# A change to a kernel

A Trainium2 kernel in raw Bass. Each change is traced through the code before it is run; then its result is given, and at the end why.

## The inputs

From the reference program:

~~~python
D_MODEL = 2048
BATCH = 1
SEQ = 256
DEPTH = 1
POOL_WINDOWS = (2, 4, 8, 16)
POOL_GROUPS = 4
POOL_WIDTH = D_MODEL // 2
POOL_GROUP_DIM = POOL_WIDTH // POOL_GROUPS
GLA_HEADS = 4
GLA_KEY_DIM = D_MODEL // 2
GLA_VALUE_DIM = D_MODEL
GLA_HEAD_K = GLA_KEY_DIM // GLA_HEADS
GLA_HEAD_V = GLA_VALUE_DIM // GLA_HEADS
GLA_GATE_RANK = 16
GLA_GATE_TAU = 16.0
GLA_CHUNK = 64
D_FF = -(-8 * D_MODEL // (3 * 256)) * 256
N_BRANCHES = 2
EPS = 1e-6
IN_SIZES = (POOL_WIDTH, GLA_KEY_DIM, GLA_KEY_DIM, GLA_VALUE_DIM, GLA_GATE_RANK, GLA_VALUE_DIM, N_BRANCHES * D_MODEL)
D_IN = sum(IN_SIZES)
DEPTH_2 = 2
MEM_TOKENS = 256
ROPE_THETA = 10000.0
Q_BLOCK = 128
MLA_HEADS = D_MODEL // 256
QK_NOPE_DIM = 128
QK_ROPE_DIM = 64
QK_HEAD_DIM = QK_NOPE_DIM + QK_ROPE_DIM
V_HEAD_DIM = 128
Q_LORA_RANK = D_MODEL // 4
KV_LORA_RANK = D_MODEL // 8
MLA_WIDTH = MLA_HEADS * V_HEAD_DIM
CONV_WIDTH = D_MODEL // 4
CONV_K = 3
MEM_HEADS = 4
MEM_HEAD_DIM = D_MODEL // 16
def setup_inputs(seed=0):
    out = dict(first_inputs(seed))
    for name, value in second_inputs(seed + 1).items():
        if name != "x":
            out[name + "_2"] = value
    return out
def setup_inputs(seed=0):
    import zlib
    import numpy as np
    out = dict(_drawn_inputs(seed))
    spreads = {}
    factors = {'b_branch_gates': 8.0,
     'q_norm_g_2': 8.0,
     'kv_norm_g_2': 8.0,
     'mem_norm_g_2': 8.0,
     'post_norm_g_2': 3.627}
    for name, (base, spread) in spreads.items():
        noise = np.random.default_rng([zlib.crc32(name.encode()), seed]).standard_normal(out[name].shape)
        drawn = base * np.exp(spread * noise) if base else spread * noise
        out[name] = __import__('jax').numpy.asarray(drawn.astype(out[name].dtype))
    for name, factor in factors.items():
        out[name] = (out[name] * factor).astype(out[name].dtype)
    return out
~~~

## The kernel

This version passes the check below. Parts that the changes do not touch are left out, as marked.

~~~python
from contextlib import ExitStack
import numpy as np
import concourse.bass as bass
from concourse import mybir
F32 = mybir.dt.float32
F32R = mybir.dt.float32r
I32 = mybir.dt.int32
ACT = mybir.ActivationFunctionType
ALU = mybir.AluOpType
AX = mybir.AxisListType
T = 256
DM = 2048
EPS = 1e-6
NRAW, NSPLIT, AHEAD = 6, 4, 3
LAST, NLAST = "o13", 8
# ... lines 16 to 20 left out
TWO_PI = 6.283185307179586
# ... lines 22 to 35 left out
PARTS = ((0, 3), (3, 3), (6, 3), (9, 2))
# ... lines 37 to 67 left out
def weight_groups(a):
    k16 = range(16)
    out = []
    def add(name, act, w, c0, n=512, kts=k16, **more):
        out.append(Group(name, act, [(w[:, c0:c0 + n], n)], kts, **more))
# ... lines 73 to 81 left out
    for c in range(4):
# ... lines 83 to 85 left out
        add(f"yb{c}", "oT", a["w_branch_b"][0], 512 * c, ev=("d", 1))
    for c in range(4):
        add(f"wo{c}", "mixT", a["w_out"][0], 512 * c, ev=("a" if c == 3 else "d", 2))
    add("mk0", "memT", a["w_mk_2"][0], 0, gain="mem0", ev=("a", 2))
    add("mv0", "memT", a["w_mv_2"][0], 0, gain="mem0", ev=("a", 2))
    def gate_up(part):
        c0, n = PARTS[part]
        for c in range(c0, c0 + n):
            add(f"fg{c}", "x2T", a["w_ffn_gate"][0], 512 * c, ev=("a", 2))
            add(f"fu{c}", "x2T", a["w_ffn_up"][0], 512 * c)
    def down(part):
        c0, n = PARTS[part]
        rows = a["w_ffn_down"][0][c0 * 512:(c0 + n) * 512, :]
        for c in range(4):
            add(f"d{part}{c}", f"fT{part % 2}", rows, 512 * c, kts=range(4 * n), ev=("a", 1) if part == 0 else ("d", 2))
# ... lines 101 to 140 left out
class Plan:
    def __init__(self, groups):
        self.groups = groups
        self.g = {g.name: g for g in groups}
        self.first, self.end, self.evac, self.slabs, self.slab_at = {}, {}, {}, [], []
        self.split, self.loaded = [], []
        n, ev, ops, landed = 0, {"a": 0, "d": 0}, 0, [0] * NRAW
        for g in groups:
# ... lines 149 to 163 left out
            self.evac[g.name] = ev[g.ev[0]]
# ... lines 165 to 190 left out
ADDS, TURNS = (4, 6, 8, 11), 9
MEM_FROM, MEM_LOADS, MEM_SPLITS = ("d30", "o00"), ((-16, -15, 6, 10), (4, 5, 14, 20)), ((1, 5, 12, 16), (8, 12, 20, 26))
ROUNDS = ((56, 60, 63, 69), (70, 74, 77, 81), (96, 100, 103, 107), (118, 122, 125, 129), (140, 144, 147, 151),
          (158, 162, 165, 169))
# ... lines 195 to 201 stand in the diff
class Waits:
    def __init__(self, engine):
        self.engine, self.seen = engine, {}
    def wait_ge(self, sem, value):
        if self.seen.get(id(sem), 0) < value:
            self.seen[id(sem)] = value
            self.engine.wait_ge(sem, value)
class Memory:
    pass
def buffers(nc, ctx):
    m = Memory()
    base = 1152
    def at(name, shape, off, dt=F32):
        return nc.alloc_sbuf_tensor_at(name, shape, dt, offset=base + int(off * 1024))
# ... lines 216 to 219 left out
    m.pb = {i: ctx.enter_context(nc.psum_tensor(f"pb{i}", [128, 512], F32)) for i in (4, 5, 6, 7)}
# ... lines 221 to 262 left out
    m.mixT = halves("mixT", 16, RB, RB + 16)
# ... lines 264 to 274 left out
    m.memA = [halves("memA0", 8, RA, RA + 16), halves("memA1", 8, RA + 8, 208)]
    m.memB = [halves("memB0", 8, RC + 44, RC + 60), halves("memB1", 8, RC + 52, RC + 68)]
    m.memS = [[at(f"memS{n}{i}", [128, 4, T], o) for i, o in enumerate((first, 4.5))] for n, first in ((0, 196), (1, 208))]
    m.facc = at("facc", [128, 2, DM], RC + 16)
    m.FST = [at(f"fst{i}", [128, 2, 512], RC + 32 + 4 * i) for i in range(2)]
# ... lines 280 to 285 stand in the diff
    m.qT = [halves(f"qT{i}", 2, RC + 16 + 4 * i, RC + 18 + 4 * i) for i in range(2)]
    m.qTr = [halves(f"qTr{i}", 1, RC + 24 + 2 * i, RC + 25 + 2 * i) for i in range(2)]
    m.kT = [halves(f"kT{i}", 2, RC + 28 + 4 * i, RC + 30 + 4 * i) for i in range(2)]
    m.qmT = halves("qmT", 4, RC + 28, RC + 32)
    m.mkS = halves("mkS", 4, RC + 36, RC + 40)
# ... lines 291 to 307 left out
    m.acts = {"hT": m.hT, "paT": m.paT, "mixT": m.mixT, "memT": m.memT, "x2T": m.x2T, "fT0": m.fT[0], "fT1": m.fT[1],
# ... lines 309 to 343 left out
    return next(i for i, (_, end) in enumerate(PIECES) if k < end)
def ready(p, act, k, layer):
# ... lines 346 to 350 left out
    if act == "mixT":
        return "mix_l", k // 2 + 1
    if act in ("memT", "memA", "memB"):
        return "mem_l", k // 4 + 1 if act == "memT" else {"memA": 4, "memB": 20}[act] + k + 1
# ... lines 355 to 360 left out
def sync_program(nc, s, m, a, cst, cpool, gains, out, p):
# ... lines 362 to 377 left out
    def spread(dst, src):
        e.dma_start(dst[:, :], src.broadcast_to([128, DM])).then_inc(s["d_bc"], 16)
    def memory_again(n):
        for c in range(4):
            yield p.first[MEM_FROM[n]] + MEM_LOADS[n][c]
            if n:
                w.wait_ge(s["mm"], p.end["mv1"])
# ... lines 385 to 390 stand in the diff
        e.dma_start(m.poolM[:, :, :, :].rearrange("p a g t -> p (a g t)"), cpool).then_inc(s["d_pm"], 16)
        yield 13
        e.dma_start(m.wpool[:, :, :], a["w_pool"][0].rearrange("g (c p) d -> p (g c) d", p=128)).then_inc(s["d_wp"], 16)
        yield 30
# ... lines 395 to 401 left out
        for n in range(8):
# ... lines 403 to 406 left out
            else:
                yield p.end[f"g{'ab'[br]}{c - 1}"] + 2
                w.wait_ge(s["ev_d"], p.evac[f"g{'ab'[br]}{c - 1}"])
# ... lines 410 to 414 left out
        w.wait_ge(s["av_m"], 8)
        for h in range(2):
            e.dma_start(m.posi[:, h:h + 1], a["positions_2"][0:1, h * 128:(h + 1) * 128].rearrange("a p -> p a")
                        ).then_inc(s["d_pos"], 16)
        e.dma_start(m.invf[:, :], cst[:, C_INV:C_INV + 32]).then_inc(s["d_pos"], 16)
# ... lines 420 to 426 stand in the diff
            e.dma_start(m.X[:, :, part(c)], x_in[:, :, part(c)]).then_inc(s["d_x"], 16)
        yield p.end["d20"] + 1
        w.wait_ge(s["mm"], p.end["mv0"])
        spread(m.BC2, a["norm_ffn_post"])
# ... lines 431 to 455 left out
    for half in range(2):
        for c in range(4):
            w.wait_ge(s["xr"], 24 + 4 * half + c + 1)
            e.dma_start(o[:, half, part(c)], m.X[:, half, part(c)]).then_inc(s["d_out"], 16)
def gpsimd_program(nc, s, m, p):
# ... lines 461 to 469 left out
    def last_part(dst, bc, loads):
        w.wait_ge(s["d_bc"], loads)
        for half in range(2):
            e.tensor_tensor(dst[:, half, part(3)], dst[:, half, part(3)], bc[:, part(3)], ALU.mult).then_inc(s["scl"], 1)
# ... lines 474 to 481 left out
    w.wait_ge(s["ev_a"], p.evac["wo3"])
# ... lines 483 to 487 left out
    for l in range(2):
# ... lines 489 to 491 left out
        if l == 0:
            inverse_root("lay0")
            w.wait_ge(s["ev_a"], p.evac["o03"])
# ... lines 495 to 499 left out
def tensor_program(nc, s, m, p):
# ... lines 501 to 503 left out
    bank = {}
    def free(b):
        if b in bank:
            w.wait_ge(s[bank[b][0]], bank[b][1])
    def turn(b, j, src):
        w.wait_ge(s["d_id"], 16)
        for half in range(2):
            o = j * T + half * 128
            ins = e.transpose(pb[b][:, o:o + 128], src[half], ident[:, :])
        return ins
    def turn_pair(b, src, f0):
        for j in range(2):
            ins = turn(b, j, [src[:, half, (f0 + j) * 128:(f0 + j + 1) * 128] for half in range(2)])
        return ins
    def row_sums(at0, src, sem, value, done, stat):
        yield at0
        free(5)
        w.wait_ge(s["nh"], 2)
        w.wait_ge(s[sem], value)
        for half in range(2):
            ins = e.matmul(pb[5][:, half:half + 1], src[:, half * 128:half * 128 + 128], m.ones, start=True, stop=True)
        ins.then_inc(s[done], 1)
        bank[5] = ("st_v", RS[stat])
    def pool(c):
        for i in range(2):
            ft0 = 4 * c + 2 * i
            yield POOL[c] + i
            free(4 + i)
            w.wait_ge(s["ev_a"], p.evac[f"p{c}"])
            w.wait_ge(s["d_pm"], 16)
            for f in range(2):
# ... lines 535 to 537 left out
                ins = e.matmul(pb[4 + i][:, o + 128:o + T], late, win[:, 1, 128:T], start=False, stop=True,
                               skip_group_check=True)
            ins.then_inc(s["pool_m"], 1)
        for i in range(2):
# ... lines 542 to 545 left out
            for f in range(2):
                o, cols = pb[4 + i][:, f * T:(f + 1) * T], slice(f * 128, (f + 1) * 128)
                for h in range(2):
# ... lines 549 to 551 left out
                    ins = e.matmul(o, wh[:, cols], dl, start=False, stop=(h == 1))
            ins.then_inc(s["pool_m"], 1)
            bank[4 + i] = ("paT_l", 2 * j + 2)
    def decay():
        for i in range(4):
# ... lines 557 to 559 left out
            free(b)
            w.wait_ge(s["ev_d"], p.evac["g"])
# ... lines 562 to 564 left out
            bank[b] = ("la_d", 3 * i + 1)
    def qk_turns(h):
        for i in range(2):
            yield (p.end[f"qk{h}"] + 8 if h else QK0) + 2 * i
            free(6 + i)
            w.wait_ge(s["ev_a"], p.evac[f"qk{h}"])
            for j in range(2):
                cols = slice((2 * i + j) * 128, (2 * i + j + 1) * 128)
                blocks = [m.ring[h % 2][:, half, cols] for half in range(2)]
                ins = turn(6 + i, j, blocks[::-1] if i else blocks)
            ins.then_inc(s["qk_t"], 1)
            bank[6 + i] = ("qk_c", 2 * h + i + 1)
    def head(h):
        V, E = m.HV[h], m.E
        at0 = p.end[f"v{h}"]
        yield at0 + 2
        free(4)
        w.wait_ge(s["la_d"], 16)
        w.wait_ge(s["d_cm"], 32)
        for half in range(2):
            for ft in range(2):
                c0, o = h * 256 + ft * 128, half * 256 + ft * 128
                ins = e.matmul(pb[4][:, o:o + 128], m.la[:, half, c0:c0 + 128], m.cM[:, half * 128:half * 128 + 128],
                               start=True, stop=True)
        ins.then_inc(s["sc_m"], 1)
        bank[4] = ("g_c", 2 * h + 1)
        for i in range(2):
            yield at0 + 22 + i
            free(4 + i)
            w.wait_ge(s["e_m"], 16 * h + 16)
            for j in range(4):
                for ft in range(2):
                    ins = e.matmul(pb[4 + i][:, j * 128:j * 128 + 128], E[:, 4 * i + j, 0, ft, :], E[:, 4 * i + j, 1, ft, :],
                                   start=(ft == 0), stop=(ft == 1))
            ins.then_inc(s["lev_m"], 1)
            bank[4 + i] = ("at_d", 9 * h + 1 + 2 * i)
        yield at0 + 31
        w.wait_ge(s["at_d"], 9 * h + 9)
        w.wait_ge(s["ev_d"], p.evac[f"v{h}"])
        for half, of in ((0, ((0, 0),)), (1, ((2, 0), (1, 1)))):
            for i, (block, rows) in enumerate(of):
                for n, (x, y) in enumerate(((0, 0), (0, 1), (1, 0))):
                    ins = e.matmul(pb[4 + half][:, :], m.ATS[x][:, block, :], V[y][:, rows, :], start=(i == 0 and n == 0),
                                   stop=(block < 2 and n == 2))
            ins.then_inc(s["av_m"], 1)
        bank[4], bank[5] = ("on_d", 2 * h + 1), ("on_d", 2 * h + 2)
        for i in range(2):
            yield at0 + 36 + i
            free(6 + i)
# ... lines 614 to 620 stand in the diff
            w.wait_ge(s["mix_d"], c + 1)
            turn_pair(6 + i, m.ring[2 * (c % 2)], 2 * i).then_inc(s["mix_t"], 1)
            bank[6 + i] = ("mix_l", 2 * c + i + 1)
    def mk_turns(l):
        for i in range(2):
            yield p.end[f"mk{l}"] + (2, 9)[l] + 2 * i
            free(6 + i)
            w.wait_ge(s["ev_a"], p.evac[f"mk{l}"])
            turn_pair(6 + i, m.MST[l], 2 * i).then_inc(s["mk_t"], 1)
            bank[6 + i] = ("mk_c", 2 * l + i + 1)
    def residual_turns(r, ats):
        for i in range(8):
            yield ats[i]
            b, c = 6 + i % 2, i // 2
            free(b)
# ... lines 636 to 648 stand in the diff
            yield at0 + i
            free(6 + i)
            w.wait_ge(s["ev_a"], p.evac[f"{name}{l}"])
            if name == "kv":
                w.wait_ge(s["kv_s"], 2 * l + 2)
            turn_pair(6 + i, S, 2 * i).then_inc(s[f"{name}_t"], 1)
            bank[6 + i] = (f"{name}_l", (l * n + i + 1) * 2)
    def attention(l, r, which):
        idx = 2 * (6 * l + r)
        if which == 0:
            j = r % 2
            for ln in range(2):
                free(4 + ln)
            if r < 2:
                w.wait_ge(s["qm_l"], 2 * l + r + 1)
                w.wait_ge(s["mk_l"], l + 1)
                w.wait_ge(s["ev_a"], p.evac[f"mv{l}"])
                for ln in range(2):
                    h = 2 * r + ln
                    for qh in range(2):
# ... lines 669 to 671 left out
                        ins = e.matmul(o, m.qmT[1][:, h, qs], m.mkS[0][:, h, :], start=False, stop=True)
                    ins.then_inc(s["sc"], 1)
            else:
# ... lines 675 to 677 left out
                w.wait_ge(s["ev_d"], p.evac[f"ukv{l}{r - 2}"])
                (qh_, ql_), (kh_, kl_) = m.qT[j], m.kT[j]
                for ln in range(2):
                    for qh in range(2):
# ... lines 682 to 686 left out
                        ins = e.matmul(o, m.qTr[j][ln][:, 0, qs], m.kpeT[1][:, 0, :], start=False, stop=True)
                    ins.then_inc(s["sc"], 1)
        if which == 1:
            for ln in range(2):
                free(6 + ln)
                w.wait_ge(s["ex"], 2 * (idx + ln) + 2)
                for kk in range(2):
                    ins = turn(6 + ln, kk, [m.P[ln][:, qh, kk * 128:kk * 128 + 128] for qh in range(2)])
                ins.then_inc(s["pt_t"], 1)
                bank[6 + ln] = ("pt_c", idx + ln + 1)
        if which == 2:
            for ln in range(2):
                h = 2 * r + ln if r < 2 else 2 * (r - 2) + ln
                w.wait_ge(s["pt_c"], idx + ln + 1)
                for qh in range(2):
                    for kk in range(2):
                        v = m.mv[l][:, kk, h * 128:h * 128 + 128] if r < 2 else m.vt[:, kk, h, :]
                        ins = e.matmul(pb[4 + ln][:, qh * 128:qh * 128 + 128], m.PT[ln][:, kk, qh * 128:qh * 128 + 128], v,
                                       start=(kk == 0), stop=(kk == 1))
                ins.then_inc(s["pv"], 1)
                bank[4 + ln] = ("ys", 2 * (idx + ln) + 2)
        if which == 3:
            for ln in range(2):
                free(6 + ln)
                w.wait_ge(s["ys"], 2 * (idx + ln) + 2)
                turn(6 + ln, 0, [m.P[ln][:, qh, 0:128] for qh in range(2)]).then_inc(s["yt_t"], 1)
                bank[6 + ln] = ("y_l", idx + ln + 1)
    def uq_turn(l, j):
        S = m.S2[S2_OF[f"uq{j}"]]
        free(6)
        w.wait_ge(s["ev_a"], p.evac[f"uq{l}{j}"])
        for f in range(2):
            ins = turn(6, f, [S[:, half, f * 192:f * 192 + 128] for half in range(2)])
        ins.then_inc(s["uq_t"], 1)
        bank[6] = ("uq_l", 4 * l + j + 1)
    def uqr_turn(l, j):
        free(7)
        w.wait_ge(s["rp"], RP[f"uq{l}{j}"])
        turn(7, 0, [m.rope_o[:, half, :] for half in range(2)]).then_inc(s["uqr_t"], 1)
        bank[7] = ("uqr_l", 2 * (4 * l + j + 1))
    def layer(l):
# ... lines 728 to 731 left out
        free(7)
        w.wait_ge(s["rp"], RP[f"kv{l}"])
        turn(7, 0, [m.kpd[:, half, :] for half in range(2)]).then_inc(s["kp_t"], 1)
        bank[7] = ("kp_l", l + 1)
        for i in range(2):
            yield L + 50 + 2 * i
            free(6 + i)
            w.wait_ge(s["ev_a"], p.evac[f"qm{l}"])
            turn_pair(6 + i, m.S2[S2_OF["qm"]], 2 * i).then_inc(s["qm_t"], 1)
            bank[6 + i] = ("qm_l", 2 * l + i + 1)
# ... lines 742 to 765 left out
        for i in range(2):
            yield L + 171 + 2 * i
            free(6 + i)
            w.wait_ge(s["ev_d"], p.evac[f"xi{l}"])
            turn_pair(6 + i, m.S2[0], 2 * i).then_inc(s["u_t"], 1)
            bank[6 + i] = ("u_c", 2 * l + i + 1)
        for i in range(2):
            yield L + 186 + i
            free(6 + i)
            w.wait_ge(s["ev_d"], p.evac[f"gb{l}_"])
            turn_pair(6 + i, m.gates[2], 2 * i).then_inc(s["gb_t"], 1)
            bank[6 + i] = ("gbm", 2 * l + i + 1)
    def background():
        yield from row_sums(20, m.xsum, "xrd", 5, "xss", "x")
        yield from pool(0)
        yield from pool(1)
        yield from decay()
# ... lines 783 to 795 stand in the diff
                yield from mk_turns(1)
            yield from layer(l)
    w.wait_ge(s["warm"], 1)
    for _ in range(9):
        e.matmul(pb[4][:, :], m.warm[:, 0:128], m.warm[:, :], start=True, stop=True)
# ... lines 801 to 803 left out
    for i, g in enumerate(p.groups):
# ... lines 805 to 808 left out
        for k in g.kts:
# ... lines 810 to 813 left out
            if k == g.kts[0] and i >= 2:
                before = p.groups[i - 2]
                w.wait_ge(s[f"ev_{before.ev[0]}"], p.evac[before.name])
# ... lines 817 to 821 left out
            elif g.act in ("fT0", "fT1"):
                w.wait_ge(s["f_l"], 2 * PARTS[int(g.name[1])][0] + k // 2 + 1)
            else:
                sem, value = ready(p, g.act, k, layer_of)
                w.wait_ge(s[sem], value)
# ... lines 827 to 831 left out
            at0 = (n - p.slabs[j][2]) * g.n
            c = slice(at0, at0 + g.n)
            first, last = k == g.kts[0], k == g.kts[-1]
            if g.swap:
                o = acc[0:96, 0, 0:T]
                hs, ls = (x[:, 6 * at0:6 * at0 + 96] for x in (h, l))
                e.matmul(o, hs, ah[:, kk, :], start=first, stop=False)
                e.matmul(o, ls, ah[:, kk, :], start=False, stop=False)
                ins = e.matmul(o, hs, al[:, kk, :], start=False, stop=last)
            elif n == 0:
                for x, y, sem in ((ah, h, "hi"), (al, h, "hT_l"), (ah, l, "lo")):
                    w.wait_ge(s[sem], 1)
                    for half in range(2):
                        ins = e.matmul(acc[:, half, :], x[:, 0, half * 128:half * 128 + 128], y[:, c], start=(sem == "hi"),
                                       stop=False)
            elif g.name.startswith("ukv"):
                for b in range(2):
                    o, c = acc[:, 0, b * T:(b + 1) * T], slice(at0 + b * 128, at0 + b * 128 + 128)
# ... lines 850 to 852 left out
                c = slice(at0 + 256, at0 + 512)
                for half in range(2):
# ... lines 855 to 857 left out
                    ins = e.matmul(o, al[:, kk, t], h[:, c], start=False, stop=last, skip_group_check=True)
            else:
                for half in range(1 if g.name == LAST else 2):
# ... lines 861 to 864 left out
                    ins = e.matmul(o, al[:, kk, t], h[:, c], start=False, stop=last)
            if g.name != LAST:
                ins.then_inc(s["mm"], 1)
            elif last:
                ins.then_inc(s["half"], 1)
# ... lines 870 to 881 left out
def scalar_program(nc, s, m, xT, lead, p):
# ... lines 883 to 890 left out
    e.activation(m.first, m.ones, ACT.Copy).then_inc(s["sq0"], 1)
    def squares(src, into):
        n = 1
        for d in src.shape[1:]:
# ... lines 895 to 898 left out
        e.activation(m.junk[:, 0:n], src, ACT.Square, accum_out=into).then_inc(s["sq"], 1)
    def view(b, n=2):
        return m.pb[b][:, 0:n * T].rearrange("p (n t) -> p n t", t=T)
    def high_gain(b, dst, k0, gname, g0, sem):
        w.wait_ge(s["d_gain"], 16)
        for j in range(2):
            e.activation(dst[:, k0 + j, :], view(b)[:, j, :], ACT.Copy, scale=m.gcol(gname, g0 + j)).then_inc(s[sem], 1)
    def taken(i, name, dst, func=ACT.Copy, scale=None, n=512):
        acc = m.pm[p.groups.index(p.g[name]) % 2]
        w.wait_ge(s["mm"], p.end[name])
        for half in range(2):
            e.activation(dst[:, half, 0:n], acc[:, half, 0:n], func, scale=m.rs[scale][:, half:half + 1]
# ... lines 911 to 916 left out
    def out_last(name, dst):
        acc = m.pm[p.groups.index(p.g[name]) % 2]
        for half in range(2):
            e.activation(dst[:, half, part(3)], acc[:, half, :], ACT.Copy).then_inc(s["ev_a"], 1)
# ... lines 921 to 941 left out
        before = {"uq0": ("kv_t", l + 1), "uq1": ("qm_t", 2 * l + 2), "uq2": ("uq_t", 4 * l + 2),
                  "uq3": ("uq_t", 4 * l + 3)}[key]
# ... lines 944 to 998 left out
    def layer(l):
# ... lines 1000 to 1107 left out
        for i in range(2):
# ... lines 1109 to 1111 left out
            e.activation(m.uT[l][:, 2 * i:2 * i + 2, :], view(6 + i), ACT.Copy).then_inc(s["u_c"], 1)
        for i in range(2):
# ... lines 1114 to 1116 left out
            e.activation(m.yT[0][:, 8 + 2 * i:10 + 2 * i, :], m.cT[l][:, 2 * i:2 * i + 2, :], ACT.Copy
# ... lines 1118 to 1134 left out
    def background():
        for k in range(16):
            yield k - 1 if k < 2 else k // 2
            w.wait_ge(s[f"d_t{piece(k)}"], 16)
            e.activation(m.hT[0][:, k, :], m.xT[:, k, :], ACT.Copy, scale=m.lead[:, k:k + 1]).then_inc(s["hT_h"], 1)
# ... lines 1140 to 1142 left out
        def pooled(c):
            for i in range(2):
# ... lines 1145 to 1147 left out
                e.activation(m.dT[0][:, ft0:ft0 + 2, :], view(4 + i), ACT.Copy).then_inc(s["dT_h"], 1)
# ... lines 1149 to 1152 left out
        for i in range(2):
# ... lines 1154 to 1156 left out
            e.activation(m.wpS[0][:, 4 * i:4 * i + 4, :], m.wpool[:, 4 * i:4 * i + 4, :], ACT.Copy).then_inc(s["wp_h"], 1)
# ... lines 1158 to 1165 left out
        e.activation(m.wguS[:, :], m.wgu[:, :], ACT.Copy).then_inc(s["gu"], 1)
        yield p.end["g"]
        w.wait_ge(s["mm"], p.end["g"])
        e.activation(m.glrT[:, :], m.pm[0][0:96, 0, 0:T], ACT.Copy).then_inc(s["g_h"], 1)
# ... lines 1170 to 1174 left out
        for h in range(4):
            yield p.end[f"qk{h}"] if h else QK0 - 4
            if h >= 2:
                w.wait_ge(s["qk_t"], 2 * h - 2)
                w.wait_ge(s["dg"], 2 * h - 2)
# ... lines 1180 to 1185 left out
            for i in range(2):
# ... lines 1187 to 1190 left out
                e.activation((m.HQ, m.HK)[i][h][:, :, :, :].rearrange("p h f t -> p f h t"),
                             view(6 + i).rearrange("p f (h t) -> p f h t", h=2), ACT.Copy).then_inc(s["qk_c"], 1)
# ... lines 1193 to 1195 left out
            for half in range(2):
                e.activation(m.HV[h][0][:, half, :], acc[:, half, :], ACT.Copy, scale=m.rs["x"][:, half:half + 1]
                             ).then_inc(s["v_h"], 1)
            yield p.end[f"v{h}"] + 3
            w.wait_ge(s["sc_m"], h + 1)
            if h:
                w.wait_ge(s["sd"], 17 * h)
            G = m.pb[4][:, :].rearrange("p (h f t) -> p h f t", h=2, f=2)
            e.activation(m.G[:, 0:2, :, :], G, ACT.Copy).then_inc(s["g_c"], 1)
            w.wait_ge(s["g_c"], 2 * h + 1)
            e.activation(m.G[:, 2, :, :], m.G[:, 0, :, :], ACT.Copy).then_inc(s["g_c"], 1)
            for n, (l, _) in enumerate(WORKED):
                yield p.end[f"v{h}"] + 7 + n
                w.wait_ge(s["sd"], 17 * h + DIFFS[l or 7])
                X = m.E[:, l, 0:2, :, :] if l != 6 else m.E[:, l, 1:2, :, :]
                e.activation(X, X, ACT.Exp).then_inc(s["sc_e"], 1)
            yield p.end[f"r{h}"]
            if h >= 2:
                w.wait_ge(s["oT_t"], 2 * h - 2)
            taken(0, f"r{h}", m.ring[2 + h % 2], ACT.Silu, "x")
            yield p.end[f"v{h}"] + 27
            w.wait_ge(s["at_d"], 9 * h + 8)
            if h:
                w.wait_ge(s["av_m"], 2 * h)
            e.activation(m.ATS[0][:, :, :], m.AT[:, :, :], ACT.Copy).then_inc(s["a_h"], 1)
            yield p.end[f"v{h}"] + 32
            for half in range(2):
                w.wait_ge(s["av_m"], 2 * h + half + 1)
                squares(m.pb[4 + half][:, :], m.ssq[f"h{h}"][:, half:half + 1])
            for i in range(2):
                yield p.end[f"v{h}"] + 37 + i
                w.wait_ge(s["oT_t"], 2 * h + i + 1)
                high_gain(6 + i, m.oT[h][0], 2 * i, "gla", 2 * i, "oT_h")
        for c in range(4):
            for br in range(2):
                yield p.end[f"g{'ab'[br]}{c}"] + 2
                G = m.ring[2 * (c % 2) + br]
# ... lines 1233 to 1242 stand in the diff
                                 ).then_inc(s["rp_a"], 1)
        for c in range(2):
            yield p.end[f"wo{c}"]
            out_squares(f"wo{c}", "wo", c)
        for c in range(4):
# ... lines 1248 to 1250 left out
            e.activation(m.memT[0][:, 4 * c:4 * c + 4, :], m.memR[c][:, :, :], ACT.Copy).then_inc(s["mem_h"], 1)
# ... lines 1252 to 1264 left out
        for i in range(2):
            yield p.end["mk0"] + 3 + 2 * i
            w.wait_ge(s["mk_t"], i + 1)
            e.activation(m.mkT[0][:, 2 * i:2 * i + 2, :], view(6 + i), ACT.Copy).then_inc(s["mk_c"], 1)
# ... lines 1269 to 1271 left out
        yield p.end["mv0"]
        taken(0, "mv0", m.mv[0], scale="mem")
        for q, (c0, n) in enumerate(PARTS):
            for c in range(c0, c0 + n):
# ... lines 1276 to 1290 stand in the diff
                    acc = m.pm[p.groups.index(p.g[f"d0{c}"]) % 2]
                    w.wait_ge(s["mm"], p.end[f"d0{c}"])
                    w.wait_ge(s["xr"], 8)
                    e.activation(m.facc[:, :, part(c)], acc[:, :, :], ACT.Copy).then_inc(s["ev_a"], 1)
        for c in range(4):
            yield from memory_high(0, c)
            yield p.end[f"d3{c}"] + (c < 3)
            w.wait_ge(s["ev_d"], p.evac[f"d3{c}"])
# ... lines 1299 to 1305 left out
    for j, (g, kts, _) in enumerate(p.slabs):
# ... lines 1307 to 1314 left out
        elif j >= NSPLIT:
            w.wait_ge(s["mm"], p.slab_end(j - NSPLIT))
        if g.swap:
            e.activation(six(h, len(kts)), once(r, len(kts)), ACT.Copy).then_inc(s["hi"], 1)
        elif g.gain is None:
            n = len(kts) * g.n
            e.activation(h[:, 0:n], r[:, 0:n], ACT.Copy).then_inc(s["hi"], 1)
        else:
            for i, k in enumerate(kts):
                c = slice(i * g.n, (i + 1) * g.n)
                e.activation(h[:, c], r[:, c], ACT.Copy, scale=m.gcol(g.gain, k)).then_inc(s["hi"], 1)
    while due <= p.steps:
        due = next(bg, p.steps + 1)
def vector_program(nc, s, m, p):
    e = nc.vector
    w = Waits(e)
# ... lines 1331 to 1336 stand in the diff
                        ).then_inc(s[sem], 1)
    def low_gain(b, dst, k0, gname, g0, after, value, sem):
        w.wait_ge(s["d_gain"], 16)
        w.wait_ge(s[after], value)
        for j in range(2):
            e.scalar_tensor_tensor(dst[1][:, k0 + j, :], view(b)[:, j, :], m.gcol(gname, g0 + j),
                                   dst[0][:, k0 + j, :].bitcast(F32), ALU.mult, ALU.subtract).then_inc(s[sem], 1)
    def variance(name, width, squares, four=True):
        src = m.ssq[name]
        w.wait_ge(s["sq"], squares)
        if four:
            e.tensor_reduce(m.sum[name], src.rearrange("p (h c) -> p h c", h=2), AX.X, ALU.add).then_inc(s["st_r"], 1)
            red[0] += 1
            w.wait_ge(s["st_r"], red[0])
            src = m.sum[name]
        e.tensor_scalar(m.var[name], src, 1.0 / width, EPS, ALU.mult, ALU.add).then_inc(s["st_v"], 1)
    def squares_added(sq, out, sem, done, ats):
        yield ats[0]
        w.wait_ge(s[sem], 2)
        e.tensor_tensor(sq[:, 0:4, :], sq[:, 0:4, :], sq[:, 4:8, :], ALU.add).then_inc(s[done], 1)
        yield ats[1]
        w.wait_ge(s[sem], 4)
# ... lines 1359 to 1368 left out
    def token_variance(name, sem):
        w.wait_ge(s[sem], 1)
# ... lines 1371 to 1373 left out
    def scaled_out(name, dst, c, bc, loads, squares):
# ... lines 1375 to 1377 left out
        for half in range(2):
            e.tensor_tensor(dst[:, half, part(c)], acc[:, half, :], bc[:, part(c)], ALU.mult).then_inc(s["ev_d"], 1)
    def add(r, tag, src, cs):
        for half in range(2):
            e.scalar_tensor_tensor(m.X[:, half, cs], src[:, half, cs], m.rs[tag][:, half:half + 1], m.X[:, half, cs],
                                   ALU.mult, ALU.add).then_inc(s["xr"], 1)
    def last_halves():
        acc, src = banks(LAST), m.ssq["lay1"].rearrange("p (h c) -> p h c", h=2)
        w.wait_ge(s["sq"], SQ["o12"])
        e.tensor_reduce(m.sum["lay1"], src[:, :, 0:3], AX.X, ALU.add).then_inc(s["st_r"], 1)
# ... lines 1388 to 1391 left out
        for half in range(2):
# ... lines 1393 to 1396 left out
            e.tensor_tensor(m.WO2[:, half, part(3)], acc[:, half, :], m.BC3[:, part(3)], ALU.mult).then_inc(s["ev_d"], 1)
            w.wait_ge(s["rstd"], RS[f"lay1{half}"])
            w.wait_ge(s["ev_d"], p.evac[LAST] - 1 + half)
            for c in range(4):
                e.scalar_tensor_tensor(m.X[:, half, part(c)], m.WO2[:, half, part(c)], m.rs["lay1"][:, half:half + 1],
                                       m.X[:, half, part(c)], ALU.mult, ALU.add).then_inc(s["xr"], 1)
    def low_x(r, i, gname):
        dst = (m.x2T, m.xT3, m.xT3)[r]
        low_gain(6 + i % 2, dst, 2 * i, gname, 2 * i, "xt_h", 16 * r + 2 * i + 2, "xt_l")
    def residual(l, tag, src, before):
        r, F = l + 1, p.first[BETWEEN[l]]
        for c in range(4):
# ... lines 1409 to 1416 left out
            add(r, tag, src, part(c))
# ... lines 1418 to 1422 left out
    def memory_low(n, c):
# ... lines 1424 to 1430 left out
        for k in range(4):
            w.wait_ge(s["mem_h"], 16 * n + 4 + 4 * c + k + 1)
            e.scalar_tensor_tensor(piece[1][:, c % 2 * 4 + k, :], m.memS[n][c % 2][:, k, :], m.gcol("mem1", 4 * c + k),
                                   piece[0][:, c % 2 * 4 + k, :].bitcast(F32), ALU.mult, ALU.subtract
                                   ).then_inc(s["mem_l"], 1)
    def rope(src, dst, heads, first):
        x1, x2 = src
        d1, d2 = dst
# ... lines 1439 to 1442 left out
        w.wait_ge(s["rp_a"], 2)
        w.wait_ge(s["rp"], first)
        e.tensor_tensor(v[0], x1, cb, ALU.mult).then_inc(s["rp"], 1)
        e.tensor_tensor(v[1], x2, sb, ALU.mult).then_inc(s["rp"], 1)
        e.tensor_tensor(v[2], x2, cb, ALU.mult).then_inc(s["rp"], 1)
        e.tensor_tensor(v[3], x1, sb, ALU.mult).then_inc(s["rp"], 1)
        w.wait_ge(s["rp"], first + 2)
        e.tensor_tensor(d1, v[0], v[1], ALU.subtract).then_inc(s["rp"], 1)
        w.wait_ge(s["rp"], first + 4)
        e.tensor_tensor(d2, v[2], v[3], ALU.add).then_inc(s["rp"], 1)
    def rope_tables():
        n = [0]
        def step(fn, *args):
            if n[0]:
                w.wait_ge(s["rp"], n[0])
            fn(*args).then_inc(s["rp"], 1)
# ... lines 1459 to 1470 left out
        rest, src = TWO_PI, an
        for i, bits in enumerate((8, 18, 29, 48)):
            c = float(np.floor(rest * 2.0 ** bits + 0.5) / 2.0 ** bits) if bits < 48 else float(np.float32(rest))
            rest -= c
            for part_of in (qh, ql):
                step(e.scalar_tensor_tensor, r, part_of, -c, src, ALU.mult, ALU.add)
                src = r
# ... lines 1478 to 1526 left out
    def uq_rope(l, j):
        S = m.S2[S2_OF[f"uq{j}"]][:, :, 0:384].rearrange("p a (h d) -> p a h d", h=2)
# ... lines 1529 to 1533 left out
    def layer(l):
# ... lines 1535 to 1549 left out
        e.tensor_copy(m.kpd[:, :, 64:128], m.kpd[:, :, 0:64]).then_inc(s["rp"], 1)
# ... lines 1551 to 1603 left out
        for ft in range(4):
# ... lines 1605 to 1607 left out
            c0, c1, c2 = (m.gcol(f"conv{l}", 4 * i + ft) for i in range(3))
# ... lines 1609 to 1612 left out
            before, after = (strided(m.uT[l], ft * T + o, (d, 2), (1, 127)) for o, d in ((1, 127), (0, 129)))
# ... lines 1614 to 1652 left out
        e.scalar_tensor_tensor(D, R[:, :, 0:256], 1.0 / 16.0, R[:, :, 256:512], ALU.mult, ALU.mult).then_inc(s["dg"], 1)
        w.wait_ge(s["dg"], 2 * h + 1)
        e.tensor_reduce(m.diag, D, AX.X, ALU.add).then_inc(s["dg"], 1)
    def head(h):
        at0 = p.end[f"v{h}"]
        E, AT, G = m.E, m.AT, m.G
# ... lines 1659 to 1667 left out
        for n, (l, mm) in enumerate(WORKED):
# ... lines 1669 to 1672 left out
            if l == 7:
                end, middle = (G[:, b, :, c:c + 1].broadcast_to([128, 2, 64]) for b, c in ((0, 0), (1, 63)))
                e.tensor_tensor(E[:, 7, 0, :, 0:64], end, G[:, 0, :, 0:64], ALU.subtract).then_inc(s["sd"], 1)
                w.wait_ge(s["sd"], 17 * h + DIFFS[0])
                e.tensor_tensor(E[:, 7, 0, :, 64:128], E[:, 0, 0, :, 64:128], end, ALU.add).then_inc(s["sd"], 1)
                e.tensor_copy(E[:, 7, 1, :, 0:64], G[:, 1, :, 0:64]).then_inc(s["sd"], 1)
                e.tensor_tensor(E[:, 7, 1, :, 64:128], G[:, 1, :, 64:128], middle, ALU.add).then_inc(s["sd"], 1)
                continue
            if l != 6:
                to = strided(G, 256 + mm - 1, (257, 2), (2 * mm, 128 // mm), (0, mm))
                e.tensor_tensor(key_columns(E, l, mm), to, woven(G, 256, mm), ALU.subtract).then_inc(s["sd"], 1)
            if l == 0:
                e.tensor_copy(query_columns(E, l, mm), woven(G, 0, mm)).then_inc(s["sd"], 1)
            else:
                since = strided(G, mm, (255, 2), (2 * mm, 128 // mm), (0, mm))
                e.tensor_tensor(query_columns(E, l, mm), woven(G, 0, mm), since, ALU.subtract).then_inc(s["sd"], 1)
        for n, (l, mm) in enumerate(WORKED):
            if n % 2 == 0:
                yield at0 + 13 + n
            w.wait_ge(s["qk_c"], 2 * h + 2)
            w.wait_ge(s["sc_e"], 8 * h + n + 1)
# ... lines 1694 to 1699 left out
            if l == 6:
                e.tensor_copy(ke, keys).then_inc(s["e_m"], 1)
            else:
                e.tensor_tensor(ke, ke, keys, ALU.mult).then_inc(s["e_m"], 1)
            e.tensor_tensor(qe, qe, queries, ALU.mult).then_inc(s["e_m"], 1)
        n = 9 * h
        for i in range(2):
            yield at0 + 23 + i
            w.wait_ge(s["d_cm"], 32)
            w.wait_ge(s["lev_m"], 2 * h + i + 1)
            w.wait_ge(s["dg"], 2 * h + 2)
            if h:
                w.wait_ge(s["at_d"], n)
            k = (4, 3)[i]
            e.tensor_tensor(m.TMP[:, 4 * i:4 * i + k, :], m.pb[4 + i][:, 0:128 * k].rearrange("p (l t) -> p l t", l=k),
                            m.cMask[:, 512 * i:512 * i + 128 * k].rearrange("p (l t) -> p l t", l=k), ALU.mult
                            ).then_inc(s["at_d"], 1)
        if h:
            w.wait_ge(s["a_h"], h)
        e.tensor_scalar(AT[:, 2, :], m.pb[5][:, 384:512], 1.0 / 16.0, None, ALU.mult).then_inc(s["at_d"], 1)
        w.wait_ge(s["at_d"], n + 2)
        e.tensor_reduce(m.AC[:, :], m.TMP[:, :, :].rearrange("p l t -> p t l"), AX.X, ALU.add).then_inc(s["at_d"], 1)
        yield at0 + 25
        for half in range(2):
            w.wait_ge(s["at_d"], n + 4)
            e.tensor_tensor(AT[:, half, :], m.AC[:, :], m.cM[:, 256 + 128 * half:384 + 128 * half], ALU.mult
                            ).then_inc(s["at_d"], 1)
            w.wait_ge(s["at_d"], n + 5 + 2 * half)
            e.scalar_tensor_tensor(AT[:, half, :], m.ident[:, :], m.diag[:, half:half + 1], AT[:, half, :], ALU.mult, ALU.add
                                   ).then_inc(s["at_d"], 1)
        yield at0 + 28
        w.wait_ge(s["a_h"], h + 1)
        if h:
            w.wait_ge(s["av_m"], 2 * h)
        e.tensor_tensor(m.ATS[1][:, :, :], AT[:, :, :], m.ATS[0][:, :, :].bitcast(F32), ALU.subtract).then_inc(s["at_d"], 1)
        R = m.ring[2 + h % 2]
        for half in range(2):
            yield at0 + 32 + half
# ... lines 1738 to 1741 left out
            w.wait_ge(s["ev_a"], p.evac[f"r{h}"])
            e.scalar_tensor_tensor(R[:, half, :], m.pb[4 + half][:, :], m.rs[f"h{h}"][:, half:half + 1], R[:, half, :],
                                   ALU.mult, ALU.mult).then_inc(s["on_d"], 1)
        for i in range(2):
            yield at0 + 37 + i
            low_gain(6 + i, m.oT[h], 2 * i, "gla", 2 * i, "oT_h", 4 * h + 2 * i + 2, "oT_l")
    def pooled(c):
        for i in range(2):
            ft0, j = 4 * c + 2 * i, 2 * c + i
            yield POOL[c] + 1 + i
            low(4 + i, m.dT, ft0, 2, "dT_h", j + 1, "dT")
# ... lines 1753 to 1756 left out
    def decay():
# ... lines 1758 to 1770 left out
        for i in range(4):
# ... lines 1772 to 1774 left out
            e.tensor_tensor(lo, lo, m.latmp[:, i, :], ALU.subtract).then_inc(s["la_d"], 1)
    def background():
        w.wait_ge(s["d_t0"], 16)
        for k in range(16):
            yield k - 1 if k < 2 else k // 2
            w.wait_ge(s["hT_h"], k + 1)
            e.scalar_tensor_tensor(m.hT[1][:, k, :], m.xT[:, k, :], m.lead[:, k:k + 1], m.hT[0][:, k, :].bitcast(F32),
                                   ALU.mult, ALU.subtract).then_inc(s["hT_l"], 1)
# ... lines 1783 to 1785 left out
        for i in range(2):
            yield POOL[0] - 3 + i
            w.wait_ge(s["wp_h"], i + 1)
            e.tensor_tensor(m.wpS[1][:, 4 * i:4 * i + 4, :], m.wpool[:, 4 * i:4 * i + 4, :],
                            m.wpS[0][:, 4 * i:4 * i + 4, :].bitcast(F32), ALU.subtract).then_inc(s["wp_l"], 1)
# ... lines 1791 to 1793 left out
        e.tensor_tensor(m.wguS[32:64, :], m.wgu[32:64, :], m.wguS[32:64, :].bitcast(F32), ALU.subtract).then_inc(s["gu"], 1)
        yield p.end["g"] + 1
        w.wait_ge(s["g_h"], 1)
        e.tensor_tensor(m.glrT[64:96, :], m.pm[0][64:96, 0, 0:T], m.glrT[64:96, :].bitcast(F32), ALU.subtract
                        ).then_inc(s["ev_d"], 1)
# ... lines 1799 to 1803 left out
        for c in range(4):
            for br in range(2):
                name = f"g{'ab'[br]}{c}"
                yield p.end[name]
                acc, G = banks(name), m.ring[2 * (c % 2) + br]
                w.wait_ge(s["mm"], p.end[name])
# ... lines 1810 to 1817 stand in the diff
            for br in range(2):
                name = f"y{'ab'[br]}{c}"
                yield p.end[name]
                acc, G = banks(name), m.ring[2 * (c % 2) + br]
                w.wait_ge(s["mm"], p.end[name])
                w.wait_ge(s["sig"], 2 * c + br + 1)
                e.tensor_tensor(G[:, :, :], acc[:, :, :], G[:, :, :], ALU.mult).then_inc(s["ev_d"], 1)
            yield p.end[f"yb{c}"] + 1
            G0, G1 = m.ring[2 * (c % 2)], m.ring[2 * (c % 2) + 1]
            w.wait_ge(s["ev_d"], p.evac[f"yb{c}"])
# ... lines 1828 to 1836 stand in the diff
            if c == 1:
                for i in range(4):
                    yield 501 + 2 * i
                    w.wait_ge(s["mem_h"], i + 1)
                    e.tensor_tensor(m.memT[1][:, 4 * i:4 * i + 4, :], m.memR[i][:, :, :],
                                    m.memT[0][:, 4 * i:4 * i + 4, :].bitcast(F32), ALU.subtract).then_inc(s["mem_l"], 1)
# ... lines 1843 to 1848 left out
        for c in range(4):
# ... lines 1850 to 1852 left out
            w.wait_ge(s["ev_d"], p.evac["wo2"])
# ... lines 1854 to 1861 left out
        for q, (c0, n) in enumerate(PARTS):
            for c in range(c0, c0 + n):
                yield p.end[f"fu{c}"]
                acc, S = banks(f"fu{c}"), m.FST[c % 2]
                w.wait_ge(s["mm"], p.end[f"fu{c}"])
                w.wait_ge(s["ev_a"], p.evac[f"fg{c}"])
# ... lines 1868 to 1876 stand in the diff
                    if d == 3:
                        yield from memory_low(0, c)
                    yield p.end[name]
                    acc = banks(name)
                    w.wait_ge(s["mm"], p.end[name])
                    if d == 1:
                        w.wait_ge(s["ev_a"], p.evac[f"d0{c}"])
                    else:
                        w.wait_ge(s["ev_d"], p.evac[f"d{d - 1}{c}"])
                    for half in range(2):
                        e.tensor_tensor(m.facc[:, half, part(c)], acc[:, half, :], m.facc[:, half, part(c)], ALU.add
                                        ).then_inc(s["ev_d"], 1)
# ... lines 1889 to 1898 left out
        yield from residual(1, "lay0", m.WO2, ("ev_d", p.evac["o02"]))
# ... lines 1900 to 1904 left out
    for j, (g, kts, _) in enumerate(p.slabs):
# ... lines 1906 to 1911 left out
        if g.swap:
            e.tensor_tensor(six(l, len(kts)), once(r, len(kts)), six(h, len(kts)).bitcast(F32), ALU.subtract
                            ).then_inc(s["lo"], 1)
        elif g.gain is None:
            n = len(kts) * g.n
            e.tensor_tensor(l[:, 0:n], r[:, 0:n], h[:, 0:n].bitcast(F32), ALU.subtract).then_inc(s["lo"], 1)
        else:
            w.wait_ge(s["d_gain"], 16)
            for i, k in enumerate(kts):
                c = slice(i * g.n, (i + 1) * g.n)
                e.scalar_tensor_tensor(l[:, c], r[:, c], m.gcol(g.gain, k), h[:, c].bitcast(F32), ALU.mult, ALU.subtract
# ... lines 1923 to 1980 left out
~~~

## The check

Each version is built for the chip and then run in the instruction-level simulator with its race detector on. The run must end, and the outputs must be finite and agree with the reference within bounds. A version can fail by a data race, a semaphore race, a deadlock, NaN or inf, wrong values, a read of memory that it has not written, or a refusal by the build. The simulator fills memory that was never written with NaN and refuses most reads of bytes that still belong to an earlier tile.

## Change 1, to the kernel above

~~~diff
--- before.py
+++ after.py
@@ -195,7 +195,7 @@
 UQ_N, UQ_R = (71, 91, 113, 135), (79, 95, 117, 139)
 S2_OF = {"ql": 0, "kv": 1, "qm": 0, "uq0": 1, "uq1": 0, "uq2": 0, "uq3": 0, "gc": 0}
 SEMAPHORES = """mm hi lo ev_a ev_d nh sq st_r st_v rstd scl sq0 warm xsq xrd xss msq mrd mss hT_h hT_l pool_m wp_h wp_l dT_h dT paT_h paT_l gu g_h la_m la_d la_a qk_t
-qk_c sc_m g_c sd sc_e e_m lev_m dg v_h at_d a_h av_m on_d oT_t oT_h oT_l sig mix_d mix_t mix_h mix_l mem_h mem_l rp rp_a xr xt_t
+qk_c sc_m g_c sd sc_e e_m lev_m dg v_h at_d a_h av_m on_d oT_t oT_h oT_l sig mix_d mx_r mix_t mix_h mix_l mem_h mem_l rp rp_a xr xt_t
 xt_h xt_l mk_t mk_c f_t f_h f_l fs_d sc mx ex rl pt_t pt_c pv ys yt_t y_h y_l ql_t ql_h ql_l kv_t kv_h kv_l kp_t kp_c qm_t
 qm_c qm_l mk_h mk_l kp_l uq_t uq_c uq_l uqr_t uqr_c uqr_l kv_s uk_c u_t u_c cv_d gb_t gbm c_h c_l half d_id d_t0 d_t1 d_t2 d_t3 d_t4 d_t5 d_t6 d_gain d_pm d_wp d_wgu d_bg
 d_cm d_bi0 d_bi1 d_bc d_pos d_m0 d_m1 d_m2 d_m3 d_x d_out""".split() + [f"raw{i}" for i in range(NRAW)]
@@ -280,6 +280,7 @@
     m.fT = [halves("fT0", 12, RA, RA + 12), halves("fT1", 12, RC + 40, RC + 52)]
     m.BC2 = at("BC2", [128, DM], RA + 24)
     m.xT3 = halves("xT3", 16, RB, RB + 16)
+    m.turned = at("turned", [128, 4, T], 4.5)
     m.yT = halves("yT", 16, RA, RA + 16)
     m.qlT = halves("qlT", 4, RA + 8, RA + 24)
     m.kvT = halves("kvT", 2, RA + 6, RA + 22)
@@ -385,6 +386,8 @@
                 w.wait_ge(s["yt_t"], 12)
             if c >= 2:
                 w.wait_ge(s["mem_l"], 16 * n + 4 + 4 * (c - 1))
+            elif n == 0 and c == 1:
+                w.wait_ge(s["f_l"], 22)
             e.dma_start(m.memS[n][c % 2][:, :, :], a["memT"][:, 4 * c:4 * c + 4, :]).then_inc(s[f"d_m{c}"], 16)
     def background():
         yield 9
@@ -420,7 +423,7 @@
         for c in range(4):
             yield 483 + 3 * c
             w.wait_ge(s["mm"], p.end["yb3"])
-            w.wait_ge(s["mix_t"], 8)
+            w.wait_ge(s["mix_t"], 2)
             e.dma_start(m.memR[c][:, :, :], a["memT"][:, 4 * c:4 * c + 4, :]).then_inc(s[f"d_m{c}"], 16)
         for c in range(4):
             yield 495 + 3 * c
@@ -614,7 +617,8 @@
             w.wait_ge(s["on_d"], 2 * h + 2)
             turn_pair(6 + i, m.ring[2 + h % 2], 2 * i).then_inc(s["oT_t"], 1)
             bank[6 + i] = ("oT_l", 4 * h + 2 * i + 2)
-    def mix_turns(c):
+    def mix_turns():
+        c = 3
         for i in range(2):
             yield p.end[f"yb{c}"] + 5 + i
             free(6 + i)
@@ -636,13 +640,6 @@
             w.wait_ge(s["xr"], 8 * r + 2 * c + 2)
             turn_pair(b, m.X, 2 * i).then_inc(s["xt_t"], 1)
             bank[b] = ("xt_l", 16 * r + 2 * i + 2)
-    def ffn_turns(c):
-        for i in range(2):
-            yield p.end[f"fu{c}"] + 3 + i
-            free(6 + i)
-            w.wait_ge(s["ev_d"], p.evac[f"fu{c}"])
-            turn_pair(6 + i, m.FST[c % 2], 2 * i).then_inc(s["f_t"], 1)
-            bank[6 + i] = ("f_l", 2 * c + i + 1)
     def lat_turns(l, name, n, at0):
         S = m.S2[S2_OF[name]]
         for i in range(n):
@@ -783,13 +780,10 @@
         for h in range(4):
             yield from qk_turns(h)
             yield from head(h)
-        for c in range(4):
-            yield from mix_turns(c)
+        yield from mix_turns()
         yield from row_sums(522, m.msum, "mrd", 5, "mss", "mem")
         yield from mk_turns(0)
         yield from residual_turns(0, [p.end["wo3"] + 21 + i for i in range(8)])
-        for c in range(11):
-            yield from ffn_turns(c)
         for l in range(2):
             yield from residual_turns(l + 1, [p.first[BETWEEN[l]] + TURNS + 2 * i for i in range(8)])
             if l:
@@ -1233,10 +1227,14 @@
                 w.wait_ge(s["ev_d"], p.evac[f"g{'ab'[br]}{c}"])
                 e.activation(G[:, :, :], G[:, :, :], ACT.Sigmoid).then_inc(s["sig"], 1)
             for i in range(2):
-                yield p.end[f"yb{c}"] + 6 + i
+                yield p.end[f"yb{c}"] + (6 if c == 3 else 11) + i
                 w.wait_ge(s["av_m"], 8)
-                w.wait_ge(s["mix_t"], 2 * c + i + 1)
-                e.activation(m.mixT[0][:, 4 * c + 2 * i:4 * c + 2 * i + 2, :], view(6 + i), ACT.Copy).then_inc(s["mix_h"], 1)
+                if c == 3:
+                    w.wait_ge(s["mix_t"], i + 1)
+                else:
+                    w.wait_ge(s["mx_r"], c + 1)
+                e.activation(m.mixT[0][:, 4 * c + 2 * i:4 * c + 2 * i + 2, :],
+                             view(6 + i) if c == 3 else m.turned[:, 2 * i:2 * i + 2, :], ACT.Copy).then_inc(s["mix_h"], 1)
                 if c == 3:
                     w.wait_ge(s["rp"], 17 + 4 * i)
                     e.activation((m.sinT, m.cosT)[i][:, :, :], (m.rtmp[0][:, 1, :, :], m.rtmp[3][:, 0, :, :])[i], ACT.Sin
@@ -1276,15 +1274,16 @@
                 yield p.end[f"fg{c}"]
                 w.wait_ge(s["rstd"], RS["r0"])
                 if c >= 2:
-                    w.wait_ge(s["f_t"], 2 * c - 2)
+                    w.wait_ge(s["f_t"], c - 1)
                 taken(0, f"fg{c}", m.FST[c % 2], ACT.Silu, "r0")
                 for i in range(2):
-                    yield p.end[f"fu{c}"] + 4 + i
+                    yield p.end[f"fu{c}"] + 10 + i
                     k = 4 * (c - c0) + 2 * i
                     w.wait_ge(s["mm"], p.end["mv0"] if q < 2 else p.end[f"d{q - 2}3"])
                     w.wait_ge(s["sq"], SQ["r0"])
-                    w.wait_ge(s["f_t"], 2 * c + i + 1)
-                    e.activation(m.fT[q % 2][0][:, k:k + 2, :], view(6 + i), ACT.Copy).then_inc(s["f_h"], 1)
+                    w.wait_ge(s["f_t"], c + 1)
+                    e.activation(m.fT[q % 2][0][:, k:k + 2, :], m.turned[:, 2 * i:2 * i + 2, :], ACT.Copy
+                                 ).then_inc(s["f_h"], 1)
             if q == 1:
                 for c in range(4):
                     yield p.end[f"d0{c}"]
@@ -1331,6 +1330,21 @@
     red = [0]
     def view(b, n=2):
         return m.pb[b][:, 0:n * T].rearrange("p (n t) -> p n t", t=T)
+    def turn(src, at0, sem, written, value):
+        yield at0
+        w.wait_ge(s[written], value)
+        for row in range(4):
+            of = src[32 * row:32 * row + 32, :, :].rearrange("p h (k r c) -> p h k r c", r=4, c=32)
+            for r in range(4):
+                if r % 2 == 0:
+                    yield at0 + 2 * row + r // 2
+                to = m.turned[32 * r:32 * r + 32, :, :].rearrange("p k (h a t) -> p h k a t", h=2, a=4)
+                ins = e.transpose(to[:, :, :, row, :], of[:, :, :, r, :])
+        ins.then_inc(s[sem], 1)
+    def low_turned(i, dst, k0, after, value, sem):
+        w.wait_ge(s[after], value)
+        e.tensor_tensor(dst[1][:, k0:k0 + 2, :], m.turned[:, 2 * i:2 * i + 2, :], dst[0][:, k0:k0 + 2, :].bitcast(F32),
+                        ALU.subtract).then_inc(s[sem], 1)
     def low(b, dst, k0, n, after, value, sem):
         w.wait_ge(s[after], value)
         e.tensor_tensor(dst[1][:, k0:k0 + n, :], view(b, n), dst[0][:, k0:k0 + n, :].bitcast(F32), ALU.subtract
@@ -1810,8 +1824,6 @@
                 w.wait_ge(s[f"d_bi{br}"], 16 * c + 16)
                 w.wait_ge(s["qk_t"], 8)
                 w.wait_ge(s["oT_t"], 8)
-                if c >= 2:
-                    w.wait_ge(s["mix_t"], 2 * c - 2)
                 for half in range(2):
                     e.scalar_tensor_tensor(G[:, half, :], acc[:, half, :], m.rs["x"][:, half:half + 1], m.BI[br][:, :],
                                            ALU.mult, ALU.add).then_inc(s["ev_d"], 1)
@@ -1828,9 +1840,14 @@
             e.tensor_tensor(G0[:, :, :], G0[:, :, :], G1[:, :, :], ALU.add).then_inc(s["mix_d"], 1)
             if c == 3:
                 yield from rope_tables()
-            for i in range(2):
-                yield p.end[f"yb{c}"] + 6 + i
-                low(6 + i, m.mixT, 4 * c + 2 * i, 2, "mix_h", 2 * c + i + 1, "mix_l")
+                for i in range(2):
+                    yield p.end[f"yb{c}"] + 6 + i
+                    low(6 + i, m.mixT, 4 * c + 2 * i, 2, "mix_h", 2 * c + i + 1, "mix_l")
+            else:
+                yield from turn(G0, p.end[f"yb{c}"] + 2, "mx_r", "mix_d", c + 1)
+                for i in range(2):
+                    yield p.end[f"yb{c}"] + 12 + i
+                    low_turned(i, m.mixT, 4 * c + 2 * i, "mix_h", 2 * c + i + 1, "mix_l")
         for c in range(3):
             yield p.end[f"wo{c}"]
             scaled_out(f"wo{c}", m.WO, c, m.BC, 16, SQ[f"wo{c}"])
@@ -1868,9 +1885,10 @@
                 for half in range(2):
                     e.scalar_tensor_tensor(S[:, half, :], acc[:, half, :], m.rs["r0"][:, half:half + 1], S[:, half, :],
                                            ALU.mult, ALU.mult).then_inc(s["ev_d"], 1)
+                yield from turn(S, p.end[f"fu{c}"] + 1, "f_t", "ev_d", p.evac[f"fu{c}"])
                 for i in range(2):
-                    yield p.end[f"fu{c}"] + 4 + i
-                    low(6 + i, m.fT[q % 2], 4 * (c - c0) + 2 * i, 2, "f_h", 2 * c + i + 1, "f_l")
+                    yield p.end[f"fu{c}"] + 11 + i
+                    low_turned(i, m.fT[q % 2], 4 * (c - c0) + 2 * i, "f_h", 2 * c + i + 1, "f_l")
             for d in ((1,) if q == 2 else (2, 3) if q == 3 else ()):
                 for c in range(4):
                     name = f"d{d}{c}"
~~~

### Trace

1. Hunks in order.
- SEMAPHORES gains `mx_r`.
- `buffers` adds `m.turned`, [128, 4, 256] fp32 at 4.5 KiB past the base.
- `memory_again` adds a wait on `f_l` 22 for n = 0, c = 1.
- The `memR` loads wait for `mix_t` 2 instead of 8.
- `mix_turns` on TensorE keeps only c = 3.
- `ffn_turns` is deleted, with its uses of banks 6 and 7 and of `f_t`.
- TensorE's background calls follow suit.
- ScalarE's mix copies read `m.turned` for c < 3, later by 5 steps.
- ScalarE's FFN copies read `m.turned`, with `f_t` now counted once per c.
- VectorE gains `turn` and `low_turned`.
- VectorE drops its `mix_t` wait before rewriting the ring.
- VectorE's mix and FFN tails call the new helpers.

2. Space for `m.turned`. It is 4 * 256 * 4 = 4096 bytes, covering 4.5 to 8.5 KiB. The printed `memS` line puts `memS[0][1]` and `memS[1][1]`, of the same shape, at 4.5 too. It therefore adds no extent, but it aliases those two. Other tenants of this range stand in left-out lines and are not guessed at.

3. Does a memory load overwrite `turned` while it is in use? For n = 0, c = 1 the DMA now waits for `f_l` 22. `f_l` rises twice per c for 11 values of c, so 22 is the last `low_turned`. Each `low_turned` first waits for `f_h`, so ScalarE's reads are also finished. c = 3 waits for `mem_l` and follows c = 1 on the sync queue. For n = 1, `mm` at `mv1` is waited for, long after. Uses c = 0 and 2 go to `memS[n][0]` at 196 or 208. The alias closes at the added `elif`.

4. Can that sync wait block the weights needed to reach it? It stands at `p.first["d30"] - 15`. The vector loop runs d2 and d3 after part 3, and down(2) has four groups of 12 steps, so `d30` starts about 48 steps after `fu10`. The wait therefore stands about 33 steps after it. The last `low_turned` is due at `p.end["fu10"] + 12`. The roughly 20 steps between are available for slabs split AHEAD = 3. The slab-size lines are left out; with two k tiles a slab, three slabs are 6 steps. No cycle shows.

5. Index map of `turn`. Source: partition 32*row + t, half h, column k*128 + r*32 + c. `of[:, :, :, r, :]` has shape [32, 2, 4, 32]. Destination `to[:, :, :, row, :]` has shape [32, 2, 4, 32] on partitions 32r to 32r+31, at k*256 + h*128 + row*32 + t. Blockwise transposition sends the source at (t, c) to partition 32r + c, column t. That is feature k*128 + 32r + c at token h*128 + 32row + t, the layout that `turn_pair` with `view` gave: feature block j at j*T + half*128.
- row 0, r 0: partitions 0-31 to 0-31.
- row 1, r 2: source partitions 32-63, destination 64-95, tokens 32-63 of each half.
- row 3, r 3: source 96-127, destination 96-127.
The sixteen instructions write sixteen disjoint regions and cover all 128 partitions and all 1024 columns.

6. Is the instruction legal? The Trainium skill's page on VectorE gives its transpose as going to SBUF in 32x32 blocks. Every block here is 32 by 32, partition starts are multiples of 32, and each instruction has one input, so the two-input quadrant hang does not arise. Input and output have a partition dim and three free dims; the innermost is contiguous and nothing after dim 0 steps partitions. Both are fp32, and fp32 blocks are only moved. The Trainium skill does not state a dtype limit for this transpose, so some risk with the builder's checks remains.

7. First read of the source by `turn`. For the mix it waits for `mix_d` c + 1, the add that finishes G0. For the FFN it waits for `ev_d` at `p.evac["fu{c}"]`, the second in-place half. Both are semaphore waits on the same engine's earlier write, which a DVE read-after-write needs. Closed.

8. Only the last transpose increments. Does it vouch for the other fifteen? The Trainium skill's TensorE page states that VectorE's queue is strict FIFO, and an engine-attached increment fires on completion of its instruction. The fifteen precede it on that FIFO. ScalarE waits for `mx_r` c + 1 or `f_t` c + 1, and `low_turned` waits for `mix_h` or `f_h`, which follows that wait. So VectorE's own read of `turned` also has a semaphore chain back to the last transpose.

9. Reuse of `turned`. Mix c = 0: transposes at `yb0`+2 to +9, scalar copies at +11 and +12, low parts at +12 and +13. The c = 1 transposes wait for `mix_d` 2, incremented by an add queued after the c = 0 low parts; those had waited for `mix_h` 2. Scalar reads and vector reads are thus both ordered before the rewrite. Mix c = 2 to FFN c = 0 passes through `ev_d` of `fu0` in the same way. FFN c = 5: `f_h` 11 and 12 are waited for before `fu6` is evacuated. FFN c = 10 ends at `f_l` 22. All close.

10. FST reuse. ScalarE writes `FST[c % 2]` for c >= 2 after `f_t` c - 1. c = 2 needs the transposes of c = 0, value 1; c = 6 needs those of c = 4, value 5; c = 10 needs c = 8, value 9. Each matches.

11. Ring reuse without the `mix_t` wait. At c = 2 VectorE rewrites `ring[0]`, whose last reader is its own turn for c = 0. ScalarE waited for `mx_r` 1 before `mix_h`, and VectorE waited for `mix_h` 2, so that turn is complete. `ring[1]` was read by the add behind `mix_d` 1. At c = 3 the same holds with `mx_r` 2. Closed.

12. c = 3 on TensorE: `mix_t` becomes 1 and 2; ScalarE waits for i + 1. The bank release is `mix_l` 7 and 8, the values `low` produces after six from c = 0..2. `memR` waits for 2, hence for both c = 3 turns. Those waited for `mix_d` 4, queued behind every earlier vector turn, so older ring reads are covered. No printed consumer waits for `mix_t` above 2; whether a left-out line does is not shown.

13. Banks 6 and 7. With the FFN turns gone, the last entries are `xt_l` 14 and 16 from residual 0, and `free` in residual 1 waits for them. No ScalarE or VectorE FFN line still reads `view(6 + i)`.

14. Schedule order. Scalar FFN copies end at `fu{c}`+11 and the next `fg` ends at +16 at the earliest, or `d00` at +12 after c = 5. Vector ends at +12, and `d10` after c = 8 is also due at +12. d1 reads part 1 and d2 reads part 2, finished before; d3 needs c = 9 and 10, about 48 steps later. `wo0` stalls at k = 12 only on the c = 3 turns, which TensorE issues at +5, before that k. The fT overwrite waits on `d{q-2}3` remain. No cycle.

15. Weighing: every printed counter, alias and layout closes. The riskiest new access is the write of `m.turned` over the `memS[0][1]` bytes; its later reload is closed by `w.wait_ge(s["f_l"], 22)`. Residual risk lies in an unseen earlier tenant of 4.5 to 8.5 KiB and in the builder's view of the transpose operands. The forecast is that the version passes.

Verdict before the run: it passes the check (chance of passing: 74 in 100).

### Result

The version passed the check. It also gave the right result on a Trainium2 chip.

## Why change 1 passed

A near version failed with a data race:

~~~text
RaceCondition: Single-core race (core 0)
READ(stg0_126) without proper synchronization with prior op WRITE(stg0_126) which is DVE instruction #425, but this READ is only synchronized with DVE instructions through #423.
Prior Instruction I-18087 : DVE TensorTensor wait:S[ev_d]>=15 out=[dt.float32@stg0_126_set:[[1024, 128], [1, 1024]]] in=[dt.float32@stg0_126_set:[[1024, 128], [1, 1024]], dt.float32@stg1_127_set:[[1024, 128], [1, 1024]]] op=AluOpType.add  update:S[mix_d]++1
Current Instruction I-18088 : DVE StreamTranspose out=[dt.float32@turned_177_set:[[1024, 32], [128, 2], [256, 4], [1, 32]]] in=[dt.float32@stg0_126_set:[[1024, 32], [128, 8], [1, 32]]] 
~~~

From that version to this one:

~~~diff
--- before.py
+++ after.py
@@ -1331,5 +1331,7 @@
     def view(b, n=2):
         return m.pb[b][:, 0:n * T].rearrange("p (n t) -> p n t", t=T)
-    def turn(src, at0, sem):
+    def turn(src, at0, sem, written, value):
+        yield at0
+        w.wait_ge(s[written], value)
         for row in range(4):
             of = src[32 * row:32 * row + 32, :, :].rearrange("p h (k r c) -> p h k r c", r=4, c=32)
@@ -1843,5 +1845,5 @@
                     low(6 + i, m.mixT, 4 * c + 2 * i, 2, "mix_h", 2 * c + i + 1, "mix_l")
             else:
-                yield from turn(G0, p.end[f"yb{c}"] + 2, "mx_r")
+                yield from turn(G0, p.end[f"yb{c}"] + 2, "mx_r", "mix_d", c + 1)
                 for i in range(2):
                     yield p.end[f"yb{c}"] + 12 + i
@@ -1884,5 +1886,5 @@
                     e.scalar_tensor_tensor(S[:, half, :], acc[:, half, :], m.rs["r0"][:, half:half + 1], S[:, half, :],
                                            ALU.mult, ALU.mult).then_inc(s["ev_d"], 1)
-                yield from turn(S, p.end[f"fu{c}"] + 1, "f_t")
+                yield from turn(S, p.end[f"fu{c}"] + 1, "f_t", "ev_d", p.evac[f"fu{c}"])
                 for i in range(2):
                     yield p.end[f"fu{c}"] + 11 + i
~~~

The easiest place to break is the first read inside `turn`. VectorE writes the source in place (`G0 + G1` for the mix, the gated product in `FST` for the FFN) and then transposes it on the same engine. The TensorE turns used to read it behind a semaphore: the kept c = 3 path still has `w.wait_ge(s["mix_d"], c + 1)`, and the deleted `ffn_turns` had `w.wait_ge(s["ev_d"], p.evac[f"fu{c}"])`. Moving the reader onto the writer's engine does not remove that need.

The near version's `turn` had no wait. Its message names the pair: the add that writes `stg0_126` and increments `mix_d`, and the StreamTranspose that reads it, synchronized only through #423 while the add is #425. The added `w.wait_ge(s[written], value)`, with `"mix_d", c + 1`, closes this. The FFN call gets `"ev_d", p.evac[f"fu{c}"]`; the message does not name that pair.

The deciding rule comes from the message and from the Trainium skill's VectorE page: the DRAIN does not make a same-engine read-after-write safe. The near version on a chip: not run. Reuse of `turned` is ordered by the `mix_h`/`f_h` waits in `low_turned` together with the `mix_d`/`ev_d` waits in `turn`, and the later reload of its bytes by `w.wait_ge(s["f_l"], 22)`.

The trace in hindsight. The forecast was right. Step 7 decided it: it quoted the `mix_d` and `ev_d` waits and said a same-engine read needs them, which is what the near version's message shows. Steps 8 to 11 close completion of the sixteen transposes and reuse of `turned`, `FST` and the ring.

Step 6 is false on one count, "Input and output have a partition dim and three free dims": the message's emitted input is `[[1024, 32], [128, 8], [1, 32]]`, two free dims, since h and k merge; only the output has three. The pass settles its doubt over fp32 transpose operands, and the chip result agrees.

Step 4 guessed slab sizes and group order from left-out lines. Steps 2 and 12 left other tenants of the range and other `mix_t` waits open; the race detector found no fault there.

To carry over. When a transpose moves from TensorE to VectorE, check that its read of a tile VectorE has just written still waits on the writer's semaphore, because queue order and the DRAIN do not make that same-engine read safe.
